# A change to a kernel

A Trainium2 kernel in raw Bass. Each change is traced through the code before it is run; then its result is given, and at the end why.

## The inputs

From the reference program:

~~~python
D_MODEL = 1024
BATCH = 1
SEQ = 512
DEPTH = 2
DEC_BATCH = 8
DEC_SEQ = 4
PAST_LEN = 4096
PAGE_SIZE = 128
N_MIXERS = 2
N_CONV_LAYERS = (DEPTH + 1) // 2
N_GLA_LAYERS = DEPTH // 2
D_FF = ((8 * D_MODEL // 3 + 255) // 256) * 256
CONV_WIDTH = 31
GLA_HEADS = 4
GLA_DK = D_MODEL // 2 // GLA_HEADS
GLA_DV = D_MODEL // GLA_HEADS
GLA_DKT = GLA_HEADS * GLA_DK
GLA_DVT = GLA_HEADS * GLA_DV
GLA_GATE_RANK = 16
GLA_TAU = 16.0
GLA_CHUNK = 32
EPS = 1e-6
kernel_name = 'macaron_conformer_conv_gla_hybrid_step'
_drawn_inputs = setup_inputs
def setup_inputs(seed: int = 0) -> dict:
    key = jax.random.key(seed)
    ks = iter(jax.random.split(key, 32))
    nrm = lambda shape, scale: jax.random.normal(next(ks), shape, jnp.float32) * scale
    gain = lambda shape: 1.0 + 0.02 * jax.random.normal(next(ks), shape, jnp.float32)
    d_in = 2 * GLA_DKT + 2 * GLA_DVT + GLA_GATE_RANK
    return {
        'x_prompt': nrm((BATCH, SEQ, D_MODEL), 1.0),
        'x_sample': nrm((DEC_BATCH, DEC_SEQ, D_MODEL), 1.0),
        'state_conv': nrm((N_CONV_LAYERS, DEC_BATCH, CONV_WIDTH - 1, D_MODEL), 0.5),
        'state_gla': nrm((N_GLA_LAYERS, DEC_BATCH, GLA_HEADS, GLA_DK, GLA_DV), 1.0),
        'norm_ffn_pre': gain((DEPTH, D_MODEL)),
        'norm_mix': gain((DEPTH, D_MODEL)),
        'norm_ffn_post': gain((DEPTH, D_MODEL)),
        'norm_final': gain((D_MODEL,)),
        'ffn_w_gate': nrm((DEPTH, 2, D_MODEL, D_FF), D_MODEL ** -0.5),
        'ffn_w_up': nrm((DEPTH, 2, D_MODEL, D_FF), D_MODEL ** -0.5),
        'ffn_w_down': nrm((DEPTH, 2, D_FF, D_MODEL), D_FF ** -0.5),
        'conv_w_pw1': nrm((N_CONV_LAYERS, D_MODEL, 2 * D_MODEL), D_MODEL ** -0.5),
        'conv_b_pw1': nrm((N_CONV_LAYERS, 2 * D_MODEL), 0.02),
        'conv_w_dw': nrm((N_CONV_LAYERS, CONV_WIDTH, D_MODEL), CONV_WIDTH ** -0.5),
        'conv_b_dw': nrm((N_CONV_LAYERS, D_MODEL), 0.02),
        'conv_ln_g': gain((N_CONV_LAYERS, D_MODEL)),
        'conv_ln_b': nrm((N_CONV_LAYERS, D_MODEL), 0.02),
        'conv_w_pw2': nrm((N_CONV_LAYERS, D_MODEL, D_MODEL), D_MODEL ** -0.5),
        'conv_b_pw2': nrm((N_CONV_LAYERS, D_MODEL), 0.02),
        'gla_w_in': nrm((N_GLA_LAYERS, D_MODEL, d_in), D_MODEL ** -0.5),
        'gla_w_gate2': nrm((N_GLA_LAYERS, GLA_GATE_RANK, GLA_DKT), GLA_GATE_RANK ** -0.5),
        'gla_b_gate': nrm((N_GLA_LAYERS, GLA_DKT), 0.1),
        'gla_onorm_g': gain((N_GLA_LAYERS, GLA_DV)),
        'gla_w_out': nrm((N_GLA_LAYERS, GLA_DVT, D_MODEL), GLA_DVT ** -0.5),
    }
def setup_inputs(seed=0):
    import zlib
    import numpy as np
    out = dict(_drawn_inputs(seed))
    spreads = {}
    factors = {'norm_ffn_pre': 3.729,
     'norm_ffn_post': 5.102,
     'norm_final': 8.195,
     'conv_ln_g': 10.227,
     'conv_ln_b': 10.649,
     'gla_onorm_g': 55.718,
     'conv_b_pw1': 2.698,
     'conv_b_pw2': 7.193}
    for name, (base, spread) in spreads.items():
        noise = np.random.default_rng([zlib.crc32(name.encode()), seed]).standard_normal(out[name].shape)
        drawn = base * np.exp(spread * noise) if base else spread * noise
        out[name] = __import__('jax').numpy.asarray(drawn.astype(out[name].dtype))
    for name, factor in factors.items():
        out[name] = (out[name] * factor).astype(out[name].dtype)
    return out
~~~

## The kernel

This version passes the check below. Parts that the changes do not touch are left out, as marked.

~~~python
from contextlib import ExitStack
import concourse.bass as bass
from concourse import mybir
ALU = mybir.AluOpType
ACT = mybir.ActivationFunctionType
AX_X = mybir.AxisListType.X
F32 = mybir.dt.float32
F32R = mybir.dt.float32r
I32 = mybir.dt.int32
P = 128
RING = 4
AHEAD = 3
SLOT_K = 8
SLOT_W = 160
LN_EXP = "natural_log_exp_and_others"
def build(nc, x_prompt, x_sample, state_conv, state_gla, norm_ffn_pre, norm_mix, norm_ffn_post, norm_final,
# ... lines 17 to 19 left out
    _, SEQ, D = x_prompt.shape
    NB, DEC, _ = x_sample.shape
    NS = NB * DEC
    T = SEQ + NS
    HALF = T // 2
    M = D // P
    DFF = ffn_w_gate.shape[3]
    F = DFF // P
    TAPS = conv_w_dw.shape[1]
    HIST = TAPS - 1
    _, _, H, DK, DV = state_gla.shape
# ... lines 31 to 34 left out
    TT = SEQ // P
    VB = DV // P
# ... lines 37 to 42 left out
    with ctx:
# ... lines 44 to 55 left out
        XG = taken[0]
        xg_hi = sb("xg_hi", [P, M, T], F32R)
        xg_lo = sb("xg_lo", [P, M, T], F32R)
        HHI = taken[0]
        h_hi = sb("h_hi", [P, F, T], F32R)
        taken[0] += (HHI - taken[0]) % 512
        HLO = taken[0]
# ... lines 63 to 84 left out
        ident = sb("ident", [P, P])
# ... lines 86 to 92 left out
        C_ON = C_BG + H
        NPAR = C_ON + VB
        par = sb("par", [P, NPAR])
        wdw = sb("wdw", [P, TAPS * M])
# ... lines 97 to 103 left out
        BLK = T * 4
        A0, B0 = HHI + M * BLK, HLO + M * BLK
        FC, KH, COMBOS = F // 2, M // 2, 7
        B11, T1, B21, B22, T2, T4, T3 = range(COMBOS)
        PART = KH * HALF * 4
        xc_hi = at("xc_hi", [P, COMBOS, KH, HALF], F32R, XG)
        xc_lo = at("xc_lo", [P, COMBOS - 1, KH, HALF], F32R, A0)
        xc_raw = at("xc_raw", [P, COMBOS - 1, KH, HALF], F32, A0)
        xe_lo = at("xe_lo", [P, COMBOS, KH, HALF], F32R, A0)
        t3_lo = at("t3_lo", [P, KH, HALF], F32R, XG + COMBOS * PART)
        t3_raw = at("t3_raw", [P, KH, HALF], F32, XG + COMBOS * PART)
# ... lines 115 to 131 left out
        W_PLACES = [
            {"A": Place("w0a", 2, o, o + 2 * HS), "U": Place("w0u", 1, o + 4 * HS, None),
             "B": Place("w0b", 1, o + 5 * HS, o + 6 * HS), "C": Place("w0c", 2, o + 7 * HS, o + 9 * HS),
             "D": Place("w0d", 2, o + 11 * HS, o + 13 * HS)},
            {"A": Place("w1a", 2, EXTRA, EXTRA + 2 * HS), "U": Place("w1u", 1, REM, None),
             "B": Place("w1b", 1, EXTRA + 4 * HS, EXTRA + 5 * HS),
             "C": Place("w1c", 2, EXTRA + 6 * HS, EXTRA + 8 * HS),
             "D": Place("w1d", 2, REM + HS, REM + 3 * HS)}]
        ENTRY_PLACE = dict(W_PLACES[1], U=Place("weu", 1, HHI + 5 * BLK, None),
                           D=Place("wed", 2, HLO + 6 * BLK, HHI + 6 * BLK))
        NEXT_PLACE = dict(W_PLACES[0], A=Place("wna", 2, B0, B0 + 2 * HS), U=Place("wnu", 1, HLO + 5 * BLK, None))
        FIRST_PLACE = dict(W_PLACES[1], U=Place("wfu", 1, B0, None), D=Place("wfd", 2, B0 + HS, REM + 3 * HS))
        xin = at("xin", [P, TT + 1, D], F32, HHI)
        pin = at("pin", [P, P], F32, HLO)
        win = at("win", [P, 2, P], F32, HLO + 512)
        xin_sq = at("xin_sq", [P, 2, D], F32, HLO + 2048)
        xin_ss = at("xin_ss", [P, TT + 1], F32, HLO + 2048 + 8192)
        rdiag = at("rdiag", [P, TT + 1, P], F32, HLO + 4096 + 8192)
        xtok = at("xtok", [P, TT + 1, D], F32, XG)
        gain = at("gain", [P, D], F32, XG + 20480)
# ... lines 152 to 156 left out
        tail_out = at("tail_out", [P, D], F32, B0 + M * BLK + 8192)
        prod = at("prod", [P, NS, TAPS], F32, TA)
        hist_in = at("hist_in", [P, 2, 2, P], F32, REM)
        assert NS * TAPS <= 2 * T
# ... lines 161 to 164 left out
        DVE_TAPS = [TAPS - 1 - ACT_TAPS - n for n in PE_TAPS]
# ... lines 166 to 179 left out
        S = at("S", [P, 2, H, DV], F32, o)
# ... lines 181 to 213 left out
        ps = nc.alloc_psum_tensor("ps", [P, 8, BANK], F32)
        def bank_pair(pair):
            return ps[:, 2 * pair:2 * pair + 2, 0:HALF]
        def halves(ap):
            return ap.rearrange("p (c n) -> p c n", c=2)
        def sem(name):
            return ctx.enter_context(nc.semaphore(name))
# ... lines 221 to 227 stand in the diff
        s_xsq = sem("s_xsq")
        s_diag = sem("s_diag")
        s_r0 = sem("s_r0")
        s_par = sem("s_par")
        s_parc = sem("s_parc")
# ... lines 233 to 235 left out
        w_done = sem("w_done")
        u_init = sem("u_init")
# ... lines 238 to 265 left out
        x_split = sem("x_split")
# ... lines 267 to 360 left out
        SPLITS = {0: 0, 1: 1, 4: 2, 5: 3}
        BEGIN = 4
        NATURAL = tuple(range(M))
# ... lines 364 to 368 left out
        def fast_ffn(index, layer, which, q, e, r, order, plain=0):
# ... lines 370 to 392 left out
        f00 = fast_ffn(0, 0, 0, 0, 0, 0, (NATURAL, NATURAL), plain=BEGIN)
# ... lines 394 to 407 left out
        f00.next_sum, f10.next_sum = FastStage(), FastStage()
        f00.next_sum.e, f00.next_sum.squares = 1, 0
# ... lines 410 to 432 left out
        KV_PAIR = (PAIR_B, PAIR_A, PAIR_B, PAIR_A, PAIR_B, PAIR_A, PAIR_B, PAIR_B)
        KV_BEFORE = (None, None, 0, 1, 2, 3, 4, 6)
        def kv_place(s):
            pair = KV_PAIR[s // 4]
# ... lines 437 to 445 left out
        PRODUCTS = ((1, 3, "A", 0, B11), (5, 1, "C", 0, T1), (2, 0, "A", 1, B21), (6, 3, "C", 1, T2),
                    (3, 1, "D", 1, B22), (4, 2, "B", 0, T4), (7, 3, "D", 0, T3))
        LANES, HEAD = ((0, 2, 4, 6), (1, 3, 5)), 6
        gates_in, ups_in, narrow_in = {}, {}, {}
        def pair_at(g):
            if g in (f00.g0, f11.g0):
# ... lines 452 to 470 left out
        for s in (f00, f01, f10, f11):
            if s.plain:
                s0 = s.up.s0
                done = [s0 + 2 * s.plain - RING + (r - s0) % RING + 1 for r in range(RING)]
                last_use.update({(1, name): (w_done, s0 + 1) for name in "AUBC"})
                last_use[1, "D"] = (w_done, s0 + 3)
                last_use.update({(0, "A"): (w_done, s0 + 1 if s is f11 else done[0]), (0, "B"): (w_done, done[1]),
                                 (0, "C"): (w_done, max(done[1:3])), (0, "D"): (w_done, done[2])})
# ... lines 479 to 490 left out
        for name in "AUBCD":
            free_pair[f01.g0 + 1, name] = (w_done, pw2.s0 + (5 if name == "A" else 7))
        uses = {}
        for s in (f00, f01, f10, f11):
# ... lines 495 to 501 left out
        for s, s0 in ((f00, pw1.s0), (f10, gz.s0)):
# ... lines 503 to 510 left out
        for s in (f00, f01, f10, f11):
# ... lines 512 to 525 left out
        def moving(t, k, c):
            if t is xc_hi or t is xe_lo:
                return t[:, ((B11, T3), (B21, B22))[k // KH][c], k % KH, :]
            return t[:, k, c * HALF:(c + 1) * HALF]
# ... lines 530 to 532 left out
        def load_slot(sp, j, i, per, source):
            wait(sp, w_done, j + per * i - RING + 1)
            nk = source.shape[0] // P
            sp.dma_start(w_raw[j % RING][:, 0:nk, 0:P], source.rearrange("(k p) m -> p k m", p=P)).then_inc(
                w_loaded[j % RING], 16)
        def load_pair(sp, s, c, j):
# ... lines 539 to 546 left out
            if g == f00.g0 + FC - BEGIN + 1:
# ... lines 548 to 554 left out
            for name, rows in (("U", up[0:KH * P, col:col + P]), ("B", up[KH * P:, col:col + P])):
                sp.dma_start(place[name].raw[:, :, :], rows.rearrange("(k p) m -> p k m", p=P)
                             ).then_inc(p_up_in[b], 16)
        def load_fast(sp, s):
# ... lines 559 to 568 stand in the diff
                        load_pair(sp, s, c, j)
                for u in range(M):
                    col = s.order[c][u] * P
                    for piece in range(2):
                        n, nk = narrow(s, c, u, piece), narrow_blocks(piece)
                        row = (FC * c + M * piece) * P
                        sp.wait_ge(*free_narrow[n])
                        sp.dma_start(narrow_place(s, c, u, piece).raw[:, 0:nk, :],
                                     down[row:row + nk * P, col:col + P].rearrange("(k p) m -> p k m", p=P)
                                     ).then_inc(narrow_in[n][0], 16)
        def load_square(sp, s, w, col0=0, blocks=M):
# ... lines 580 to 589 left out
        def low(dve, n, i=0, per=0):
            n, i = (n + per * i, 0) if isinstance(i, int) else (n, i)
            if n >= SLOTS:
                return
            dve.wait_ge(w_high, n + 1 + per * i)
            nc.vector.tensor_tensor(w_lo[n % RING][:, :, 0:P], w_raw[n % RING][:, :, 0:P],
                                    w_hi[n % RING][:, :, 0:P].bitcast(F32), ALU.subtract).then_inc(w_split, 1)
        def slot_products(pe, n, pair, a_hi, a_lo, nk=SLOT_K, k0=0, kt=SLOT_K, i=0, per=0, ready=None, halfway=None):
            pe.wait_ge(w_split, n + 1 + per * i)
            r = n % RING
            for k in range(nk):
                if ready is not None:
                    pe.wait_ge(ready[0], ready[1] + k + 1)
                if halfway is not None and k == nk // 2:
                    halfway()
# ... lines 605 to 614 stand in the diff
                    for c in range(2):
                        last = nc.tensor.matmul(
                            ps[:, 2 * pairs[j] + c, 0:HALF], w[(n + j) % RING][:, k, 0:P], moving(a, k, c),
                            start=(k == 0 and w is w_hi and a is a_hi), stop=(k == SLOT_K - 1 and a is a_lo))
                return last
            for k in range(SLOT_K):
                pe.wait_ge(*((ready[0], ready[1] + k + 1) if high_ready is None else
                             (high_ready[0], high_ready[1] + k + 1)))
                for j in range(len(pairs)):
                    if k == 0:
                        pe.wait_ge(w_split, n + j + 1)
                    products(k, j, ((w_hi, a_hi), (w_lo, a_hi)))
                    if between is None:
                        if high_ready is not None:
                            pe.wait_ge(ready[0], ready[1] + k + 1)
                        last = products(k, j, ((w_hi, a_lo),))
                        if k == SLOT_K - 1:
                            last.then_inc(w_done, 1)
                if between is not None:
                    between(k)
                    pe.wait_ge(ready[0], ready[1] + k + 1)
                    for j in range(len(pairs)):
                        last = products(k, j, ((w_hi, a_lo),))
                        if k == SLOT_K - 1:
                            last.then_inc(w_done, 1)
        def pe_stat(pe, e, pair):
            pe.wait_ge(s_acc, e)
            for c in range(2):
                last = nc.tensor.matmul(ps[:, 2 * pair + c, 0:HALF], ones[:, :], acc[:, c * HALF:(c + 1) * HALF],
# ... lines 644 to 647 left out
        def hist_bank(m):
            c, u = HIST_UNIT[m]
            return 2 * down_pair(f00, c, u + 1)
        def history_transposes(pe, m):
            n = NB // 2 * HIST
            pe.wait_ge(c_hist[m % 2], 32 * (m // 2 + 1))
            for b in range(2):
                last = nc.tensor.transpose(ps[:, hist_bank(m), b * n:(b + 1) * n],
                                           hist_in[0:n, m % 2, b, :], ident[0:n, 0:n])
            last.then_inc(c_tr, 1)
# ... lines 658 to 671 stand in the diff
                for t in range(TT):
                    nc.tensor.matmul(ps[:, bank, t * P:(t + 1) * P], ones[:, :], rdiag[:, t, :], start=True, stop=True)
                nc.tensor.matmul(ps[:, bank + 1, 0:NS], ones[:, :], rdiag[:, TT, 0:NS], start=True, stop=True).then_inc(
                    s_stat, 1)
            else:
                pe.wait_ge(evac, u0)
                pe_stat(pe, s.e, s.pairs[3])
            slot_products(pe, s0 + 2, s.pairs[2], xc_hi, xe_lo)
            if s is f00:
# ... lines 681 to 683 left out
            slot_products(pe, s0 + 3, s.pairs[3], xc_hi, xe_lo)
            for n in range(4, 2 * s.plain):
                pe.wait_ge(evac, u0 + s.pairs[0:4].index(s.pairs[n]) + 1)
                slot_products(pe, s0 + n, s.pairs[n], xc_hi, xe_lo)
        def pe_square(pe, s, a_hi, a_lo, ready, high_ready):
            wide_products(pe, s.s0, [(s.u0 + j) % 4 for j in range(2)], a_hi, a_lo, ready, high_ready)
            for j in range(2, M):
                pe.wait_ge(evac, s.u0 + j - 3)
                slot_products(pe, s.s0 + j, (s.u0 + j) % 4, a_hi, a_lo)
        def gain_col(q):
            return (q % 3 * 2 + q // 3) * M
        def act_entry_high(act, q, m):
            nc.scalar.activation(entry_rows(xc_hi, m), halves(x[:, m, :]), ACT.Copy,
                                 scale=par[:, gain_col(q) + m:gain_col(q) + m + 1]).then_inc(x_high, 1)
        def dve_entry_split(dve, q, m):
            dve.wait_ge(x_high, M * SPLITS[q] + m + 1)
            nc.vector.scalar_tensor_tensor(
                out=entry_rows(xe_lo, m), in0=halves(x[:, m, :]), scalar=par[:, gain_col(q) + m:gain_col(q) + m + 1],
                in1=entry_rows(xc_hi, m).bitcast(F32), op0=ALU.mult, op1=ALU.subtract).then_inc(x_split, 1)
        def act_x_high(act, unit, q, m):
            act.wait_ge(evac, unit + 1)
            if q < 6:
                nc.scalar.activation(xg_hi[:, m, :], x[:, m, :], ACT.Copy,
                                     scale=par[:, bass.ds(gain_col(q) + m, 1)]).then_inc(x_high, 1)
        def dve_x_split(dve, q, m):
            if q < 6:
                dve.wait_ge(x_high, M * SPLITS[q] + m + 1)
                nc.vector.scalar_tensor_tensor(
                    out=xg_lo[:, m, :], in0=x[:, m, :], scalar=par[:, bass.ds(gain_col(q) + m, 1)],
                    in1=xg_hi[:, m, :].bitcast(F32), op0=ALU.mult, op1=ALU.subtract).then_inc(x_split, 1)
        def pe_fast(pe, s):
            def one(g, which, k, t):
# ... lines 716 to 718 left out
                lo = t3_lo if combo == T3 else (xe_lo if s.plain else xc_lo)[:, combo]
                w = place.lo if t == 2 else place.hi
                a = lo[:, k, :] if t == 1 else xc_hi[:, combo, k, :]
                last = nc.tensor.matmul(ps[:, bank, 0:HALF], w[:, KH * half + k, :], a,
# ... lines 723 to 727 left out
            def product(g, which, ks, ready=None):
                for k in ks:
                    if ready is not None:
                        pe.wait_ge(xc_low, ready[k])
# ... lines 732 to 755 left out
            for c in range(2):
# ... lines 757 to 759 left out
                for j in blocks(s, c):
# ... lines 761 to 767 left out
                    else:
                        pe.wait_ge(evac, s.first.u0 + 6 + 2 * j)
                        if s is f00:
                            pe.wait_ge(c_tre, 6)
                    if c == 0 and j == 0:
                        for which in (0, 1):
                            inputs(g, which)
                            product(g, which, every, ready=early)
                        for which in (2, 3, 4, 5):
                            inputs(g, which)
                            product(g, which, every[:-1], ready=late)
                        pe.wait_ge(evac, u0)
                        pe_stat(pe, s.e, 2)
                        for which in (2, 3, 4, 5):
                            product(g, which, every[-1:], ready=late)
# ... lines 783 to 801 left out
                for u in range(M):
                    pair = down_pair(s, c, u)
# ... lines 804 to 824 left out
        def act_pair_high(act, g, name):
# ... lines 826 to 832 left out
            else:
                act.wait_ge(p_sum, 4 * g + 4)
                if g == f01.g0:
                    act.wait_ge(w_done, gz.s0)
            nc.scalar.activation(place.hi[:, :, :], place.raw[:, :, :], ACT.Copy).then_inc(p_high, 1)
        def act_narrow_high(act, s, c, u, piece):
            n, place, nk = narrow(s, c, u, piece), narrow_place(s, c, u, piece), narrow_blocks(piece)
            act.wait_ge(*narrow_in[n])
            nc.scalar.activation(place.hi[:, 0:nk, :], place.raw[:, 0:nk, :], ACT.Copy).then_inc(d_high, 1)
        def act_entry_scale(act, q, i):
            nc.scalar.activation(xc_raw[:, T1, i, :], x[:, i, 0:HALF], ACT.Copy,
                                 scale=par[:, gain_col(q) + i:gain_col(q) + i + 1])
            nc.scalar.activation(t3_raw[:, i, :], x[:, KH + i, HALF:T], ACT.Copy,
                                 scale=par[:, gain_col(q) + KH + i:gain_col(q) + KH + i + 1]).then_inc(xc_scaled, 1)
        def act_entry_combo_high(act, q, i):
            act.wait_ge(xc_sum, sums_at[q, i])
            nc.scalar.activation(xc_hi[:, T1, i, :], xc_raw[:, T1, i, :], ACT.Copy)
            nc.scalar.activation(xc_hi[:, T2:T4 + 1, i, :], xc_raw[:, T2:T4 + 1, i, :], ACT.Copy).then_inc(xc_high, 1)
        def act_combo_scale(act, q, i, late, ready):
            act.wait_ge(*ready)
            if late:
                nc.scalar.activation(xc_raw[:, B21:B22 + 1, i, :], halves(x[:, KH + i, :]), ACT.Copy,
                                     scale=par[:, gain_col(q) + KH + i:gain_col(q) + KH + i + 1]).then_inc(xc_scaled, 1)
            else:
                nc.scalar.activation(xc_raw[:, B11, i, :], x[:, i, 0:HALF], ACT.Copy,
                                     scale=par[:, gain_col(q) + i:gain_col(q) + i + 1]).then_inc(xc_scaled, 1)
# ... lines 859 to 865 left out
        def act_combo_high(act, q, i, late):
            act.wait_ge(xc_sum, sums_at[q, i, late])
            if late:
                nc.scalar.activation(xc_hi[:, B21:T3, i, :], xc_raw[:, B21:T3, i, :], ACT.Copy)
                nc.scalar.activation(xc_hi[:, T3, i, :], t3_raw[:, i, :], ACT.Copy).then_inc(xc_high, 1)
            else:
                nc.scalar.activation(xc_hi[:, B11:B21, i, :], xc_raw[:, B11:B21, i, :], ACT.Copy).then_inc(xc_high, 1)
        def first_snapshot(act, s):
# ... lines 874 to 876 left out
            nc.scalar.activation(ta[:, g % 2, 0:HALF], ps[:, 3 + 4 * group(s, 0, 0), 0:HALF], ACT.Copy).then_inc(p_snap, 1)
# ... lines 878 to 882 left out
        def act_fast(act, s):
# ... lines 884 to 894 left out
            def plain_blocks():
# ... lines 896 to 919 left out
                act.wait_ge(w_done, s0 + 2 * s.plain)
                nc.scalar.activation(xc_hi[:, T3, :, :], t3_raw[:, :, :], ACT.Copy).then_inc(xc_high, 1)
# ... lines 922 to 1000 left out
        def dve_pair_sums(dve, g, steps):
# ... lines 1002 to 1005 left out
            for step in steps:
# ... lines 1007 to 1014 left out
                elif step == 1:
                    dve.wait_ge(p_gate_in[b], 16 * (g // 2 + 1))
                    if g != f01.g0:
                        dve.wait_ge(*free_pair[g, "D"])
# ... lines 1019 to 1031 left out
        def dve_narrow_low(dve, s, c, u, piece):
            n, place, nk = narrow(s, c, u, piece), narrow_place(s, c, u, piece), narrow_blocks(piece)
# ... lines 1034 to 1057 left out
        def dve_entry_combo_low(dve, q, i):
# ... lines 1059 to 1061 left out
            nc.vector.tensor_tensor(xe_lo[:, T2:T4 + 1, i, :], xc_raw[:, T2:T4 + 1, i, :],
                                    xc_hi[:, T2:T4 + 1, i, :].bitcast(F32), ALU.subtract).then_inc(xc_low, 1)
# ... lines 1064 to 1081 left out
        def dve_combo_low(dve, q, i, late):
# ... lines 1083 to 1088 left out
            else:
                nc.vector.tensor_tensor(xc_lo[:, B11:B21, i, :], xc_raw[:, B11:B21, i, :],
                                        xc_hi[:, B11:B21, i, :].bitcast(F32), ALU.subtract).then_inc(xc_low, 1)
        def dve_fast(dve, s):
# ... lines 1093 to 1112 left out
            def plain_blocks():
# ... lines 1114 to 1125 left out
                if s is f00:
# ... lines 1127 to 1129 left out
                    nc.vector.tensor_scalar(rB[:, SEQ:T], ps[:, bank + 1, 0:NS], float(D), None, ALU.mult).then_inc(
# ... lines 1131 to 1134 left out
                for j in range(s.plain):
                    p = j % 2
                    dve.wait_ge(w_done, s0 + 2 * j + 1)
# ... lines 1138 to 1145 left out
                    dve.wait_ge(w_done, s0 + 2 * j + 2)
# ... lines 1147 to 1159 left out
            for c in range(2):
# ... lines 1161 to 1201 left out
                for u in range(M):
# ... lines 1203 to 1225 left out
                    if s is f00 and (c, u) in HIST_AT:
                        dve_history(dve, HIST_AT[c, u])
                    if c == 1 and s is not f11:
# ... lines 1229 to 1232 left out
                        else:
                            dve_x_split(dve, s.q + 1, m)
                            dve_add_square(dve, s.next_sum, u)
                            if u >= M - AHEAD:
                                low(dve, s.next_slot + u - M + AHEAD)
        pool_steps = [0]
        def pool_square_sum(pool, src, e, ready, order=NATURAL):
            for m in order:
                pool.wait_ge(*ready(order.index(m)))
# ... lines 1242 to 1256 left out
        def dve_rsqrt(dve, r, pair, stat, n=T, sums=None, terms=1, c0=0, meanwhile=None):
            cols = slice(c0, c0 + n)
            if pair is None:
                dve.wait_ge(*stat)
                nc.vector.tensor_scalar(nv[:, cols], sums, 1.0 / terms, EPS, ALU.mult, ALU.add).then_inc(s_nv, 1)
            else:
                dve_rsqrt_begin(dve, pair, stat)
# ... lines 1264 to 1266 left out
        def dve_rsqrt_begin(dve, pair, stat):
            dve.wait_ge(*stat)
            nc.vector.tensor_scalar(halves(nv[:, :]), bank_pair(pair), EPS, None, ALU.add).then_inc(s_nv, 1)
# ... lines 1270 to 1279 left out
        def act_seed(act, r, n=T, load=True, c0=0):
            cols = slice(c0, c0 + n)
            if load:
                act.preload_act_table_set(LN_EXP)
            act.wait_ge(s_nv, 3 * r + 1)
            nc.scalar.activation(ns[:, cols], nv[:, cols], ACT.Ln).then_inc(s_seed, 1)
            act.wait_ge(s_seed, 2 * r + 1)
            nc.scalar.activation(rB[:, cols], ns[:, cols], ACT.Exp, scale=-0.5).then_inc(s_seed, 1)
# ... lines 1288 to 1300 left out
        def dve_history(dve, m):
            dve.wait_ge(c_tre, m + 1)
            for t in range(DEC):
                last = nc.vector.tensor_tensor(
                    prod[:, :, :].rearrange("p (b t) j -> p b t j", t=DEC)[:, :, t, :], hist[:, :, t:t + TAPS],
                    wdw[:, :].rearrange("p (j m) -> p j m", m=M)[:, :, m].rearrange(
                        "p (o j) -> p o j", o=1).to_broadcast([P, NB, TAPS]), ALU.mult)
# ... lines 1308 to 1311 left out
            nc.vector.tensor_scalar(hs[:, m, :], hs[:, m, :], par[:, C_BDW + m:C_BDW + m + 1], None,
# ... lines 1313 to 1320 left out
            if tiles[-1] == TT:
                nc.vector.tensor_tensor(xtok[0:NS, TT, cols], row_tile(m, TT), gain[0:NS, cols],
                                        ALU.mult).then_inc(f_g, 1)
        PAR_ROWS = [(q * 2 * M, v.rearrange("l d -> (l d)")) for q, v in enumerate((norm_ffn_pre, norm_mix,
# ... lines 1325 to 1330 stand in the diff
                    loaded, 16)
        def load_taps(queue, b, loaded):
            n = TAPS * M // 2
            taps = conv_w_dw[0].rearrange("j (m p) -> (j m) p", p=P)
            queue.dma_start(win[0:n, b, :], taps[b * n:(b + 1) * n, :]).then_inc(loaded, 16)
# ... lines 1336 to 1340 left out
        def tap(j, m):
            return wdw[:, j * M + m:j * M + m + 1]
        def squares(b):
            return (ta if b % 4 < 2 else tb)[:, b % 2, :]
# ... lines 1345 to 1354 stand in the diff
                    if j < RING:
                        sp.wait_ge(d_done, ring_free[pw1.s0 + j])
                    col = (0 if j % 2 else D) + j // 2 * P
                    load_slot(sp, pw1.s0 + j, 0, 0, conv_w_pw1[0, :, col:col + P])
# ... lines 1359 to 1389 left out
            for m in range(M):
                if m == 4:
                    sp.wait_ge(w_done, gkq.s0 + 2 * H)
# ... lines 1393 to 1407 left out
        def _(pool):
            nc.gpsimd.memset(ident[:, :], 0.0).then_inc(s_const, 1)
            nc.gpsimd.memset(ones[:, :], 1.0 / D).then_inc(s_const, 1)
            nc.gpsimd.memset(xin_ss[:, :], 0.0).then_inc(s_const, 1)
            pool.wait_ge(s_const, 3)
            nc.gpsimd.affine_select(out=ident[:, :], in_=ident[:, :], compare_op=ALU.not_equal, fill=1.0, base=0,
                                    pattern=[[-1, P]], channel_multiplier=1).then_inc(s_const, 1)
# ... lines 1415 to 1421 stand in the diff
                        "c (r q m) -> c r q m", q=SHIFTS, m=M)[:, :, q, :]
                    pool.dma_start(w_shift[q * GROUP:(q + 1) * GROUP, g, :, :], taps_of_shift).then_inc(c_wshift, 16)
            pool.wait_ge(p_done, 7 * (FC - 1 - BEGIN) + DONE_POS["U"])
            for m in range(M):
# ... lines 1426 to 1433 left out
            pool.wait_ge(d_done, f00.n0 + 4 * M)
# ... lines 1435 to 1490 left out
            pool.wait_ge(p_done, 7 * (block_of(f11, 1, FC - 1) + 1))
            pool.dma_start(gain[:, :], norm_final.rearrange("(o d) -> o d", o=1).to_broadcast([P, D])).then_inc(
                f_gain, 16)
            nc.gpsimd.memset(xtok_ss[:, :, :], 0.0).then_inc(f_const, 1)
# ... lines 1495 to 1528 stand in the diff
                pe.wait_ge(c_ushift[m % 3], 16 * SHIFTS * SHIFTS * (m // 3 + 1))
                wait(pe, c_fin, m - 1)
                for n in range(ROUNDS_OF[m]):
                    for g in range(SHIFTS):
# ... lines 1533 to 1537 left out
            def moment(m, pair, src, done, terms=M):
                for c in range(2):
                    last = nc.tensor.matmul(ps[:, 2 * pair + c, 0:HALF], ones[:, :], src[:, c * HALF:(c + 1) * HALF],
# ... lines 1541 to 1548 left out
            for j in range(2):
                pe.wait_ge(evac, u0 + j - 3)
                slot_products(pe, s0 + j, j, xg_hi, xg_lo, ready=(x_split, M * SPLITS[1]) if j == 0 else None)
                if j == 0:
                    pe_stat(pe, 1, 3)
            for m in range(1, M):
                for g in range(2):
                    j = 2 * m + g
                    pe.wait_ge(evac, u0 + j - 1)
                    slot_products(pe, s0 + j, g, xg_hi, xg_lo)
# ... lines 1559 to 1571 left out
            for m in range(M):
                last = nc.tensor.transpose(ps[0:HIST + NS, 2 + m // 4, (m % 4) * P:(m % 4 + 1) * P],
                                           uext[:, m, SEQ:UEXT], ident[:, :])
# ... lines 1575 to 1580 left out
            filler_products(6, x[:, 0, 0:SEQ], 7)
# ... lines 1582 to 1587 left out
            slot_products(pe, gz.s0, gpair(gz.u0), xg_hi, xg_lo, ready=(x_split, M * SPLITS[4]))
            pe.wait_ge(evac, GN)
            pe_stat(pe, 4, AUX1)
            def transposes(k, src):
                wait(pe, g_tre, 2 * k)
                for t in range(TT):
                    nc.tensor.transpose(ps[:, 2 * AUX0, t * P:(t + 1) * P], src[:, t * P:(t + 1) * P], ident[:, :])
                nc.tensor.transpose(ps[0:NS, 2 * AUX0 + 1, 0:P], src[:, SEQ:T], ident[:, :]).then_inc(g_tr, 1)
            for j in range(M):
                pe.wait_ge(evac, gv.u0 + j - 1)
                slot_products(pe, gv.s0 + j, gpair(gv.u0 + j), xg_hi, xg_lo)
# ... lines 1599 to 1604 left out
            def gates(h):
                pair = (AUX1, AUX0)[h % 2]
                wait(pe, g_min, h - 1)
                for c in range(2):
                    last = nc.tensor.matmul(ps[:, 2 * pair + c, 0:HALF], wg2[96:128, h * DK:(h + 1) * DK],
                                            zr[96:128, c * HALF:(c + 1) * HALF], start=True, stop=True)
                last.then_inc(g_mm, 1)
            for j in range(M):
                pe.wait_ge(evac, gr.u0 + j - 1)
                slot_products(pe, gr.s0 + j, gpair(gr.u0 + j), xg_hi, xg_lo, halfway=last_transposes if j == 0 else None)
# ... lines 1615 to 1622 left out
            def kq_unit(j, halfway=None):
# ... lines 1624 to 1627 left out
                slot_products(pe, gkq.s0 + j, kq_pair(j), xg_hi, xg_lo, halfway=halfway)
# ... lines 1629 to 1678 left out
            def sample_keys(h):
                pe.wait_ge(g_tre, 2 * M + 2 * h + 1)
                nc.tensor.transpose(ps[0:NS, T_BANK, 0:P], k32[:, h % 2, SEQ:T], ident[:, :]).then_inc(g_tr, 1)
# ... lines 1682 to 1706 left out
            def rows_to_columns(b):
# ... lines 1708 to 1713 left out
                for t in range(TT):
                    last = nc.tensor.transpose(ps[:, 2 * rows_pair(b), t * P:(t + 1) * P],
                                               v_tok[:, t, b * P:(b + 1) * P], ident[:, :])
                last.then_inc(g_ot, 1)
                pe.wait_ge(g_ons, b // VB + 1)
                nc.tensor.transpose(ps[:, 2 * rows_pair(b) + 1, 0:P], o_s[:, b * P:(b + 1) * P],
                                    ident[:, :]).then_inc(g_ots, 1)
# ... lines 1721 to 1731 left out
            filler_products(2 * gwo_pair(0), x[:, 0, 0:SEQ], 1)
            rows_to_columns(0)
            rows_to_columns(1)
            filler_products(2 * gwo_pair(0), x[:, 0, 0:SEQ], 1)
            pe.wait_ge(g_tre, 2 * M + 2 * H)
            pe.wait_ge(g_S, TT * H)
            wide_products(pe, gwo.s0, [gwo_pair(0), gwo_pair(1)], h_hi, h_lo, (h_split, gla_h0), (h_high, gla_h0),
                          between=lambda k: rows_to_columns(k + 2) if k + 2 < 2 * H else None)
            for j in range(2, M):
# ... lines 1741 to 1745 left out
                slot_products(pe, gwo.s0 + j, gwo_pair(j), h_hi, h_lo,
# ... lines 1747 to 1751 left out
            def to_rows(m, tiles):
                for t in tiles:
                    last = nc.tensor.transpose(row_tile(m, t), x[:, m, t * P:min((t + 1) * P, T)], ident[:, :])
# ... lines 1755 to 1760 left out
            for u in range(M - 1):
# ... lines 1762 to 1765 left out
                for piece in range(2):
                    n, place = narrow(f11, 1, u, piece), narrow_place(f11, 1, u, piece)
                    pe.wait_ge(d_low, n + 1)
                    for k in range(narrow_blocks(piece)):
# ... lines 1770 to 1772 left out
                        for w, a in ((place.hi, fast_hi), (place.hi, fast_lo), (place.lo, fast_hi)):
                            for t in range(2):
                                last = nc.tensor.matmul(
                                    ps[:, 2 * down_pair(f11, 1, u) + t, 0:HALF], w[:, k, :],
                                    a[b][:, t * HALF:(t + 1) * HALF],
# ... lines 1778 to 1785 left out
            for t in range(2):
                for b in range(FC):
                    place, k = narrow_place(f11, 1, u, b // M), b % M
                    for w, a in ((place.hi, fast_hi), (place.hi, fast_lo), (place.lo, fast_hi)):
                        last = nc.tensor.matmul(
                            ps[:, 2 * down_pair(f11, 1, u) + t, 0:HALF], w[:, k, :],
                            a[b][:, t * HALF:(t + 1) * HALF], start=(b == 0 and w is place.hi and a is fast_hi),
# ... lines 1793 to 1805 left out
        def _(act):
            load_vectors(act, PAR_ROWS[:4], s_in)
            load_taps(act, 0, s_in)
            act.preload_act_table_set(LN_EXP)
# ... lines 1810 to 1826 stand in the diff
                nc.scalar.activation(x[:, m + 1, 0:SEQ], ps[:, m + 1, :], ACT.Copy).then_inc(s_xo, 1)
                act.wait_ge(evac, m // 2 + 1)
# ... lines 1829 to 1841 stand in the diff
                nc.scalar.activation(rdiag[:, t, :], ident[:, :], ACT.Copy, scale=rB[:, t:t + 1]).then_inc(s_diag, 1)
            act_fast(act, f00)
            act_seed(act, 1)
            act.preload_act_table(ACT.Sigmoid)
            for m in range(M):
                p = m % 2
                act.wait_ge(evac, pw1.u0 + 2 * m + 1)
                nc.scalar.activation(tb[:, p, :], tb[:, p, :], ACT.Sigmoid,
                                     bias=par[:, C_BPW1 + M + m:C_BPW1 + M + m + 1]).then_inc(a_done, 1)
# ... lines 1851 to 1857 left out
                nc.scalar.activation(cv[:, m, 0:SEQ], uext[:, m, 0:SEQ], ACT.Identity,
                                     bias=par[:, C_BDW + m:C_BDW + m + 1], scale=tap(0, m)).then_inc(c_tap0, 1)
# ... lines 1860 to 1881 left out
            act_seed(act, 2, load=False)
            act.preload_act_table(ACT.Silu)
            for m in range(M):
                act.wait_ge(c_norm, m + 1)
                nc.scalar.activation(ta[:, m % 2, :], ta[:, m % 2, :], ACT.Silu, bias=par[:, C_LNB + m:C_LNB + m + 1],
                                     scale=par[:, C_LNG + m:C_LNG + m + 1]).then_inc(a_done, 1)
# ... lines 1888 to 1901 left out
            act_seed(act, 5)
# ... lines 1903 to 1915 left out
            for h in range(H):
                act.wait_ge(g_mm, h + 1)
                nc.scalar.activation(halves(bc[:, h, :]), bank_pair((AUX1, AUX0)[h % 2]), ACT.Abs,
                                     bias=par[:, C_BG + h:C_BG + h + 1]).then_inc(g_abs, 1)
# ... lines 1920 to 1980 left out
            act_seed(act, 6, TT * H + 2, load=False)
# ... lines 1982 to 2003 left out
            act_seed(act, 7, 2, load=False, c0=TT * H + 2)
# ... lines 2005 to 2041 left out
            act_seed(act, R_FINAL, len(FIRST), load=False)
# ... lines 2043 to 2046 left out
            act_seed(act, R_FINAL + 1, len(REST), load=False, c0=REST[0])
# ... lines 2048 to 2053 left out
        def _(dve):
            dve.wait_ge(s_xs, 1)
            nc.vector.tensor_copy(x[:, :, SEQ:T], ps[:, 0, 0:M * NS].rearrange("p (m n) -> p m n", m=M)).then_inc(
                s_xse, 1)
            def block_in(m):
# ... lines 2059 to 2076 stand in the diff
            dve.wait_ge(c_zero, 1)
            dve.wait_ge(c_hs, 3 * M)
            nc.vector.tensor_reduce(same[:, :], ident[:, :].rearrange("p (q c) -> p c q", q=SHIFTS), AX_X,
                                    ALU.add).then_inc(c_same, 1)
# ... lines 2081 to 2113 left out
            for m in range(M):
                p = m % 2
                n = pw1.s0 + 2 * m
                dve.wait_ge(w_done, n + 1)
                nc.vector.tensor_tensor(halves(tb[:, p, :]), bank_pair(0), halves(rB[:, :]), ALU.mult).then_inc(evac, 1)
                dve.wait_ge(w_done, n + 2)
# ... lines 2120 to 2122 left out
                bias = par[:, C_BPW1 + m:C_BPW1 + m + 1]
# ... lines 2124 to 2129 left out
                for d in range(DEC):
# ... lines 2131 to 2134 left out
                    if d < 2 and m < M - 1:
                        low(dve, n + d + AHEAD)
# ... lines 2137 to 2139 left out
            low(dve, pw2.s0 + 1)
# ... lines 2141 to 2144 left out
            low(dve, pw2.s0 + 2)
# ... lines 2146 to 2155 left out
            for u, m in enumerate(PAIRED):
                dve.wait_ge(w_done, pw2.s0 + u + 1)
                nc.vector.scalar_tensor_tensor(
                    out=halves(x[:, m, :]), in0=bank_pair((pw2.u0 + u) % 4), scalar=par[:, C_BPW2 + m:C_BPW2 + m + 1],
                    in1=halves(x[:, m, :]), op0=ALU.add, op1=ALU.add).then_inc(evac, 1)
                if u + AHEAD < M:
                    low(dve, pw2.s0 + u + AHEAD)
# ... lines 2163 to 2176 left out
            dve.wait_ge(w_done, gz.s0 + 1)
            nc.vector.tensor_tensor(halves(zr[:, :]), bank_pair(gpair(gz.u0)), halves(rB[:, :]),
                                    ALU.mult).then_inc(evac, 1)
            low(dve, gz.s0 + AHEAD)
            for j in range(M):
                dve.wait_ge(w_done, gv.s0 + j + 1)
# ... lines 2183 to 2185 left out
                low(dve, gv.s0 + j + AHEAD)
            def r_unit(j):
                dve.wait_ge(w_done, gr.s0 + j + 1)
# ... lines 2189 to 2194 left out
            for h in range(H):
# ... lines 2196 to 2198 left out
                nc.vector.tensor_scalar(halves(la[:, h, :]), bank_pair((AUX1, AUX0)[h % 2]),
                                        par[:, C_BG + h:C_BG + h + 1], 0.0, ALU.add, ALU.min).then_inc(g_min, 1)
# ... lines 2201 to 2290 left out
            for h in range(H + 1):
                if h < H:
# ... lines 2293 to 2298 left out
                    dve.wait_ge(w_done, gkq.s0 + 2 * h + 1)
# ... lines 2300 to 2306 left out
                if h < H:
                    key_steps(h)
                    low(dve, gkq.s0 + 2 * h + AHEAD)
                    dve.wait_ge(w_done, gkq.s0 + 2 * h + 2)
# ... lines 2311 to 2364 left out
            for j in range(M):
# ... lines 2366 to 2368 left out
                dve.wait_ge(w_done, gwo.s0 + j + 1)
# ... lines 2370 to 2381 left out
            def last_half(c, semaphore):
                cols = slice(c * HALF, (c + 1) * HALF)
                dve.wait_ge(f_mm, c + 1)
                nc.vector.tensor_tensor(ns[:, cols], ps[:, bank + c, 0:HALF], rB[:, cols], ALU.mult).then_inc(d_scaled, 1)
# ... lines 2386 to 2426 left out
~~~

## The check

Each version is built for the chip and then run in the instruction-level simulator with its race detector on. The run must end, and the outputs must be finite and agree with the reference within bounds. A version can fail by a data race, a semaphore race, a deadlock, NaN or inf, wrong values, a read of memory that it has not written, or a refusal by the build. The simulator fills memory that was never written with NaN and refuses most reads of bytes that still belong to an earlier tile.

## Change 1, to the kernel above

~~~diff
--- before.py
+++ after.py
@@ -221,7 +221,10 @@
         s_const = sem("s_const")
         s_in = sem("s_in")
         s_inp = sem("s_inp")
-        s_x = [sem(f"s_x{t}") for t in range(TT + 1)]
+        s_x_sample = sem("s_x_sample")
+        s_x_first = [sem(f"s_x_first{i}") for i in range(TT // 2)]
+        s_x_late = sem("s_x_late")
+        s_gain = sem("s_gain")
         s_xs = sem("s_xs")
         s_xse = sem("s_xse")
         s_xo = sem("s_xo")
@@ -559,10 +562,18 @@
             gate, up, down = (w[s.layer, s.which] for w in (ffn_w_gate, ffn_w_up, ffn_w_down))
             for c in range(2):
                 for n in range(0 if c else 2 * s.plain):
+                    if s is f00 and n == 1:
+                        for t in range(TT):
+                            sp.dma_start(xin[:, t, XHALF:D], x_prompt[0, t * P:(t + 1) * P, XHALF:D]
+                                         ).then_inc(s_x_late, 16)
                     if s is f00 and n == 2:
+                        sp.wait_ge(s_gain, 1)
+                        load_vectors(sp, PAR_ROWS[8:], s_in)
                         sp.wait_ge(s_par, 1)
                     load_slot(sp, s.up.s0 + n, 0, 0, (gate, up)[n % 2][:, n // 2 * P:(n // 2 + 1) * P])
                     if n == RING:
+                        if s is f00:
+                            sp.wait_ge(s_xsq, TT + 1)
                         load_pair(sp, s, 0, s.plain)
                 for j in blocks(s, c):
                     if block_of(s, c, j) not in (f00.g0, f01.g0, f11.g0):
@@ -605,10 +616,11 @@
                 for w, a in ((w_hi, a_hi), (w_hi, a_lo), (w_lo, a_hi)):
                     for c in range(2):
                         last = nc.tensor.matmul(
-                            ps[:, 2 * pair + c, 0:HALF], w[r][:, k, 0:P], moving(a, k0 + k, c),
+                            ps[:, 2 * pair + c, 0:HALF], w[r][:, k if nk == SLOT_K else k0 + k, 0:P], moving(a, k0 + k, c),
                             start=(k0 + k == 0 and w is w_hi and a is a_hi),
                             stop=(k0 + k == kt - 1 and w is w_lo))
-            last.then_inc(w_done, 1)
+            if nk == SLOT_K or k0 + nk == kt:
+                last.then_inc(w_done, 1)
         def wide_products(pe, n, pairs, a_hi, a_lo, ready, high_ready=None, between=None):
             def products(k, j, parts):
                 for w, a in parts:
@@ -658,14 +670,38 @@
         def filler_products(bank, moving, n):
             for _ in range(n):
                 nc.tensor.matmul(ps[:, bank, :], ones[:, :], moving, start=True, stop=True)
+        def input_block(m, t):
+            return nc.tensor.transpose(ps[:, m, t * P:(t + 1) * P], xin[:, t, m * P:(m + 1) * P], ident[:, :])
+        def late_input(pe):
+            pe.wait_ge(s_parc, 1)
+            pe.wait_ge(s_x_late, 16 * TT)
+            for m in range(M // 2, M):
+                if m == 6:
+                    pe.wait_ge(s_in, 16 * (len(PAR_ROWS) - 4 + 1))
+                    pe.wait_ge(s_inp, 16 * (4 + 1))
+                    nc.tensor.transpose(ps[:, 6, 0:NPAR], pin[0:NPAR, :], ident[0:NPAR, 0:NPAR])
+                    for b in range(2):
+                        n = TAPS * M // 2
+                        last = nc.tensor.transpose(ps[:, 7, b * n:(b + 1) * n], win[0:n, b, :], ident[0:n, 0:n])
+                    last.then_inc(s_par, 1)
+                    pe.wait_ge(s_parc, 3)
+                for t in range(TT):
+                    last = input_block(m, t)
+                last.then_inc(u_init, 1)
         def pe_plain(pe, s):
             u0, s0 = s.up.u0, s.up.s0
             if s is f00:
                 pe.wait_ge(evac, 2)
                 pe.wait_ge(s_xo, 2)
+                for k0 in (0, SLOT_K // 2):
+                    for j in range(2):
+                        slot_products(pe, s0 + j, s.pairs[j], xc_hi, xe_lo, nk=SLOT_K // 2, k0=k0,
+                                      ready=(x_split, M * SPLITS[s.q] + k0))
+                        if j == 0 and k0 == 0:
+                            late_input(pe)
             else:
                 pe.wait_ge(evac, u0 - 2)
-            wide_products(pe, s0, s.pairs[0:2], xc_hi, xe_lo, (x_split, M * SPLITS[s.q]))
+                wide_products(pe, s0, s.pairs[0:2], xc_hi, xe_lo, (x_split, M * SPLITS[s.q]))
             if s is f00:
                 pe.wait_ge(s_diag, TT + 1)
                 bank = 2 * s.pairs[3]
@@ -1325,6 +1361,7 @@
                                                                                     norm_ffn_post))] + [
             (C_BPW1, conv_b_pw1[0]), (C_BDW, conv_b_dw[0]), (C_LNG, conv_ln_g[0]), (C_LNB, conv_ln_b[0]),
             (C_BPW2, conv_b_pw2[0]), (C_BG, gla_b_gate[0]), (C_ON, gla_onorm_g[0])]
+        XHALF, GAIN_COLS = D // 2, 3 * 2 * M
         def load_vectors(queue, rows, loaded):
             for row, v in rows:
                 queue.dma_start(pin[row:row + v.shape[0] // P, :], v.rearrange("(m p) -> m p", p=P)).then_inc(
@@ -1345,10 +1382,9 @@
         block = ctx.enter_context(nc.Block())
         @block.sync
         def _(sp):
-            sp.dma_start(xin[0:NS, TT, :], x_sample.rearrange("b t d -> (b t) d")).then_inc(s_x[TT], 16)
+            sp.dma_start(xin[0:NS, TT, :], x_sample.rearrange("b t d -> (b t) d")).then_inc(s_x_sample, 16)
             for t in range(TT):
-                sp.dma_start(xin[:, t, :], x_prompt[0, t * P:(t + 1) * P, :]).then_inc(s_x[t], 16)
-            load_vectors(sp, PAR_ROWS[8:], s_in)
+                sp.dma_start(xin[:, t, 0:XHALF], x_prompt[0, t * P:(t + 1) * P, 0:XHALF]).then_inc(s_x_first[t // 2], 16)
             load_fast(sp, f00)
             def load_projection(j):
                 if j < 2 * M:
@@ -1415,7 +1451,7 @@
             load_taps(pool, 1, s_inp)
             load_vectors(pool, PAR_ROWS[4:8], s_inp)
             nc.gpsimd.memset(hist[:, :, :], 0.0).then_inc(c_histz, 1)
-            pool.wait_ge(s_parc, 2)
+            pool.wait_ge(s_parc, 3)
             for q in range(SHIFTS):
                 for g in range(SHIFTS):
                     taps_of_shift = wdw[g * GROUP:(g + 1) * GROUP, M:(1 + SHIFTS * MAX_ROUNDS) * M].rearrange(
@@ -1495,34 +1531,23 @@
         @block.tensor
         def _(pe):
             pe.wait_ge(s_const, 4)
-            pe.wait_ge(s_x[TT], 16)
+            pe.wait_ge(s_x_sample, 16)
             for m in range(M):
                 last = nc.tensor.transpose(ps[:, 0, m * NS:(m + 1) * NS], xin[0:NS, TT, m * P:(m + 1) * P],
                                            ident[0:NS, 0:NS])
             last.then_inc(s_xs, 1)
             pe.wait_ge(s_xse, 1)
-            def input_block(m, t):
-                pe.wait_ge(s_x[t], 16)
-                return nc.tensor.transpose(ps[:, m, t * P:(t + 1) * P], xin[:, t, m * P:(m + 1) * P], ident[:, :])
-            for t in range(TT - 1):
-                for m in range(6):
-                    input_block(m, t)
-            pe.wait_ge(s_in, 16 * (len(PAR_ROWS) - 4 + 1))
-            pe.wait_ge(s_inp, 16 * (4 + 1))
-            nc.tensor.transpose(ps[:, 6, 0:NPAR], pin[0:NPAR, :], ident[0:NPAR, 0:NPAR])
-            for b in range(2):
-                n = TAPS * M // 2
-                last = nc.tensor.transpose(ps[:, 7, b * n:(b + 1) * n], win[0:n, b, :], ident[0:n, 0:n])
-            last.then_inc(s_par, 1)
-            for m in range(6):
-                input_block(m, TT - 1).then_inc(u_init, 1)
-            pe.wait_ge(s_parc, 2)
-            for m in range(6, M):
-                for t in range(TT):
+            pe.wait_ge(s_in, 16 * 5)
+            nc.tensor.transpose(ps[:, 4, 0:GAIN_COLS], pin[0:GAIN_COLS, :],
+                                ident[0:GAIN_COLS, 0:GAIN_COLS]).then_inc(s_gain, 1)
+            for t in range(TT):
+                pe.wait_ge(s_x_first[t // 2], 32)
+                for m in range(M // 2):
                     last = input_block(m, t)
-                last.then_inc(u_init, 1)
+                    if t == TT - 1:
+                        last.then_inc(u_init, 1)
             pe.wait_ge(evac, 1)
-            filler_products(0, xin[:, 0, 0:SEQ], 3)
+            filler_products(0, xin[:, 0, 0:SEQ], 2)
             pe_fast(pe, f00)
             def taps(m):
                 pe.wait_ge(c_w, m + 1)
@@ -1810,17 +1835,18 @@
             act.wait_ge(s_const, 4)
             def input_squares(i, t):
                 rows = P if t < TT else NS
-                act.wait_ge(s_x[t], 16)
+                if t == TT:
+                    act.wait_ge(s_x_sample, 16)
+                else:
+                    act.wait_ge(s_x_first[t // 2], 32)
+                    act.wait_ge(s_x_late, 16 * TT)
                 wait(act, s_xsq, i - 1)
                 nc.scalar.activation(xin_sq[0:rows, i % 2, :], xin[0:rows, t, :], ACT.Square,
                                      accum_out=xin_ss[0:rows, t:t + 1]).then_inc(s_xsq, 1)
             input_squares(0, TT)
-            for t in range(TT):
-                input_squares(t + 1, t)
-            act.wait_ge(s_par, 1)
-            nc.scalar.activation(par[:, :], ps[:, 6, 0:NPAR], ACT.Copy).then_inc(s_parc, 1)
-            nc.scalar.activation(wdw[:, :], ps[:, 7, 0:TAPS * M], ACT.Copy).then_inc(s_parc, 1)
-            act.wait_ge(s_parc, 2)
+            act.wait_ge(s_gain, 1)
+            nc.scalar.activation(par[:, 0:GAIN_COLS], ps[:, 4, 0:GAIN_COLS], ACT.Copy).then_inc(s_parc, 1)
+            act.wait_ge(s_parc, 1)
             act.wait_ge(s_xse, 1)
             def block_in(m):
                 act.wait_ge(u_init, m + 2)
@@ -1829,13 +1855,20 @@
                 act_entry_high(act, 0, m)
                 act.wait_ge(s_xo, m // 2 + 1)
                 act_entry_high(act, 0, m + 1)
+            block_in(0)
             high(act, 0)
-            block_in(0)
+            block_in(2)
             high(act, 1)
-            block_in(2)
-            act_seed(act, 0, TT + 1, load=False)
+            for t in range(TT // 2):
+                input_squares(t + 1, t)
+            act.wait_ge(s_par, 1)
+            nc.scalar.activation(par[:, GAIN_COLS:NPAR], ps[:, 6, GAIN_COLS:NPAR], ACT.Copy).then_inc(s_parc, 1)
+            nc.scalar.activation(wdw[:, :], ps[:, 7, 0:TAPS * M], ACT.Copy).then_inc(s_parc, 1)
             block_in(4)
             block_in(6)
+            for t in range(TT // 2, TT):
+                input_squares(t + 1, t)
+            act_seed(act, 0, TT + 1, load=False)
             high(act, 2)
             act.wait_ge(s_rb, 1)
             for t in range(TT + 1):
@@ -2059,18 +2092,20 @@
                 dve.wait_ge(u_init, m + 1)
                 nc.vector.tensor_copy(x[:, m, 0:SEQ], ps[:, m, :]).then_inc(evac, 1)
             block_in(0)
+            dve_entry_split(dve, 0, 0)
+            block_in(2)
+            dve_entry_split(dve, 0, 1)
             low(dve, 0)
-            block_in(2)
-            dve_entry_split(dve, 0, 0)
-            low(dve, 1)
-            dve_entry_split(dve, 0, 1)
-            block_in(4)
             dve_entry_split(dve, 0, 2)
             dve_entry_split(dve, 0, 3)
+            low(dve, 1)
+            block_in(4)
+            for m in range(4, 6):
+                dve_entry_split(dve, 0, m)
+            block_in(6)
+            for m in range(6, M):
+                dve_entry_split(dve, 0, m)
             dve_rsqrt(dve, 0, None, (s_xsq, TT + 1), TT + 1, xin_ss[:, :], D)
-            block_in(6)
-            for m in range(4, M):
-                dve_entry_split(dve, 0, m)
             low(dve, 2)
             dve_fast(dve, f00)
             dve_rsqrt(dve, 1, 3, (s_stat, 2))
~~~

### Trace

1. The diff, in order.
 - Semaphores: `s_x` (5) becomes `s_x_sample`, `s_x_first[2]`, `s_x_late` and `s_gain`, again 5.
 - `load_fast`: late halves of `xin` at n=1; vector rows 8: at n=2 behind `s_gain`; `s_xsq` wait before `load_pair` at n=4.
 - `slot_products`: weight index and `w_done` for a partial slot.
 - New `input_block` and `late_input`; `pe_plain` of f00 interleaves slots 0 and 1 by halves.
 - `XHALF`, `GAIN_COLS`; SP loads first halves; Pool waits `s_parc` 3.
 - PE prologue: gains into bank 4, m=0..3 transposed, two fillers.
 - ACT: gains copied early, squares moved, `par` copied in two parts.
 - DVE: splits reordered, rsqrt last.

2. Input semaphores. `s_x_first[t // 2]` receives two DMAs of 16 and is waited at 32. `s_x_late` receives four and is waited at 64. Neither wait can be met by partial completions of a later DMA. The Trainium skill (DMA: Bandwidth & Descriptors) says only the full count means landed, so sharing is sound when the wait takes the total. Closed.

3. `s_in`. `PAR_ROWS` has 3 + 7 = 10 entries. ACT sends 4 vectors and one taps load, 5 DMAs, or 80. SP sends rows 8 and 9, 32 more. Could PE's `pe.wait_ge(s_in, 16 * 5)` be met by SP's DMAs? SP first executes `sp.wait_ge(s_gain, 1)`, and `s_gain` is incremented by the transpose behind that very wait. Only ACT's five can reach 80. The later wait is 16·(10−4+1) = 112, the full total. No semaphore race.

4. Gain path. Three norms of 16 rows fill `pin` rows 0..47, and GAIN_COLS = 48. PE writes `ps[:, 4, 0:48]`; ACT waits `s_gain`, copies to `par[:, 0:48]`, `s_parc`=1. `late_input` waits `s_parc` 1 before transposing into bank 4, so the ACT read of bank 4 cannot meet the PE write. DVE reads of `par` columns 0..7 follow `x_high`, issued by ACT after its `s_parc` wait. ACT's later write to `par[:, 48:]` touches other bytes.

5. First transposes. Bank 0 held the sample block; `s_xse` is waited before it is overwritten. For t=0..3, m=0..3, `u_init` rises only at t=3, giving 1..4. DVE takes banks 0 and 2 at counts 1 and 3, ACT banks 1 and 3 at 2 and 4. PE has left each bank by then. The filler uses `xin[:, 0, 0:SEQ]`, 512 columns, exactly XHALF, already landed; bank 0 is free after `evac` 1.

6. Partial slots. With nk=4, k0=0: weight index 0..3, `start` at k=0, no `stop`, no `w_done` (0+4≠8). With k0=4: weights 4..7, moving blocks 4..7, `stop` at 7, `w_done` fires. The ready wait is `M * SPLITS[0] + k0 + k + 1`, so 1..4, then 5..8. Does another group's first matmul clear the open group's bits? Slot 0 stays open in its pair while `late_input` writes banks 4..7. Before slot 0's first half PE waits for evacuation of banks 0..3 only, matching two pairs there. The skill's PSUM page limits the clear to the written 2 KiB bank, and slots 0 and 1 use different pairs. Sums survive.

7. Order of `w_done`: slot 0 then slot 1, since k0=4 runs j=0, 1. Counts 1 and 2 keep their meaning. Calls with default nk=8 have an unchanged index and increment.

8. Deadlock walk.
 - ACT block_in(0) needs `u_init` 2, `evac` 1. DVE gives `evac` 1, then split 0 needs `x_high` 1.
 - ACT high(0) follows, its slot 0 load being unconditional; block_in(2) needs `u_init` 4 and `evac` 2.
 - DVE split 1, low(0), splits 2 and 3 give `x_split` 4 and `w_split` 1. PE slot 0 first half runs.
 - `late_input` makes `u_init` 5, 6 and then needs `s_in` 112. SP issues those before its own `s_par` wait, with `s_gain` already given.
 - PE gives `s_par` and waits `s_parc` 3. ACT reaches it after high(1) and two squares, needing only slot 1 and late `xin`, both issued by SP at n=1. No cycle.
 - DVE low(1) needs `w_high` 2, given by high(1). block_in(4) needs `u_init` 5; block_in(6) needs 7.
 - ACT block_in(6), last squares, `s_xsq` 5, DVE rsqrt, seed, high(2), low(2). DVE's splits 4..7 precede rsqrt, and none needs the seed.
 - SP's n=4: `w_done` 1, then `s_xsq` 5. Nothing ACT needs for the squares lies beyond it.

9. Banks 6 and 7. PE puts `pin` and `win` there, ACT copies both, and `s_parc` 3 precedes m=6 transposes. Bank 5 is copied by ACT after `u_init` 6. Before the statistics and slot 2 use pairs 2 and 3, PE has waited `x_split` 8, which follows `evac` 4 and `x_high` 8, hence `s_xo` 4. All eight banks are evacuated.

10. Aliases of `xin`. T=544, BLK=2176. `xin` spans HHI to HHI+20480; A0 = HHI+17408. `xe_lo` B11 overlaps columns 256 onward of the sample tile (HHI+16384 up). Its readers are PE's sample transposes, ended by `s_xs`, which DVE waited, and ACT's first Square. Could the DVE split overwrite it while Square reads? ACT issues Square before any `act_entry_high`. The skill's PSUM page calls ScalarE's queue strict FIFO, and the `x_high` increment comes from a later ACT instruction. This kernel uses the same completion chain where one increment covers two activations. Closed.

11. Entry place U lies at HHI+10880..12928, inside tiles 2 and 3 of `xin`. Squares for t=2,3 now come late, after which they could meet the DMA admitted by `w_done` 1. The added `sp.wait_ge(s_xsq, TT + 1)` stands just before `load_pair`. The PE reads are covered as well, since these squares follow ACT's `u_init` 8 wait. D at HHI+13056 and HLO+13056 (over `rdiag`) is guarded by `w_done` s0+3, past the statistics.

12. `xin_sq`, HLO+2048..10240, alternates with `wait(act, s_xsq, i - 1)` for every i, unchanged. `pin` at HLO..512 and `win` to 1536 stay clear of it. The only new DMA writes to `pin` use rows of their own.

13. Pool reads `wdw` behind `s_parc` 3, its new count. PE's `s_parc` 3 likewise. Whether an omitted line still names `s_x` or waits `s_parc` 2 cannot be seen.

14. Weighing: no printed line yields a fault. The riskiest access is the entry load over `xin` while squares run late, closed by the `s_xsq` wait in `load_fast`. Next is the half-open accumulation, closed by bank separation and the k0 indexing. The forecast is a pass.

Verdict before the run: it passes the check (chance of passing: 86 in 100).

### Result

The version passed the check.

## Why change 1 passed

A near version failed with a data race:

~~~text
RaceCondition: Single-core race (core 0)
WRITE(weu_raw_114) without proper synchronization with prior op READ(xin_126) which is Activation instruction #26, but this WRITE is only synchronized with Activation instructions through #25. The current op is SDMA packets on HWDGE queue of SP (qSPDynamicHW) engines 0,1,2,3,4,5,6,7,8,9,10,11,12,13,14,15 (#17 on engine 0).
Prior Instruction I-18220 : ACT Activation wait:S[s_xsq]>=2 out=[dt.float32@xin_sq_129_set+1024:[[2048, 128], [1, 1024]], dt.float32@xin_ss_130_set+2:[[5, 128], [1, 1]]] in=[dt.float32@xin_126_set+2048:[[5120, 128], [1, 1024]], 0, 1, 0] func=ActivationFunctionType.Square  update:S[s_xsq]++1
[cut]
~~~

From that version to this one:

~~~diff
--- before.py
+++ after.py
@@ -573,4 +573,6 @@
                     load_slot(sp, s.up.s0 + n, 0, 0, (gate, up)[n % 2][:, n // 2 * P:(n // 2 + 1) * P])
                     if n == RING:
+                        if s is f00:
+                            sp.wait_ge(s_xsq, TT + 1)
                         load_pair(sp, s, 0, s.plain)
                 for j in blocks(s, c):
~~~

The riskiest place is the entry "U" buffer. `U=Place("weu", 1, HHI + 5 * BLK, None)` starts at HHI+10880 and ends at HHI+12928, inside tiles 2 (8192..12288) and 3 (12288..16384) of `xin`. The change moves the squares of those tiles behind `block_in(6)` on ScalarE.

`load_pair` waits for `w_done` s0+1. That count implies `x_split` 8 and so `x_high` 8, whose last increment comes from the activation just before the first late square. It does not cover the squares. The message agrees: the write to `weu_raw_114` is ordered "through #25", and the unordered reader #26 is a Square at `xin_126_set+2048`, which is t=2, with `wait:S[s_xsq]>=2`.

The only difference, `sp.wait_ge(s_xsq, TT + 1)` under `if s is f00:`, holds SP until all five squares are complete. The transposes of `xin` are covered too, since ACT's `block_in(6)` waits for `u_init` 8 before those squares. In the old order all squares stood ahead of every `act_entry_high`, so the `x_high` chain covered them.

The rule comes from the message: a DMA may overwrite bytes that another engine's instruction reads only once the issuing engine is synchronized with their last such reader, here by a wait. The near version on a chip: not run.

The trace in hindsight. The forecast was right. Step 11 decided it: it placed "U" over tiles 2 and 3 of `xin`, saw that `w_done` 1 admits the DMA, and named the added `s_xsq` wait, exactly the pair in the near version's message.



Step 6 rested partly on a guess: `s.pairs` is left out, and the two pairs were inferred from the `evac` 2 and `s_xo` 2 waits. Step 7 covered the partial calls of `pe_plain` and calls with the default `nk`; any partial call in left-out lines was not seen. Step 13 left open whether an omitted line still used `s_x`; the build and pass settle that, and show no fault in the checker from the half-open accumulation or the `s_parc` counts.

To carry over. When reads of a staging buffer are moved later in an engine's order, check each DMA that reuses those bytes: recount which instruction its existing wait reaches, and whether the moved readers now stand behind it.
